# A change to a kernel

A Trainium2 kernel in raw Bass. Each change is traced through the code before it is run; then its result is given, and at the end why.

## The inputs

From the reference program:

~~~python
D_MODEL = 1024
BATCH = 1
SEQ = 256
DEPTH = 2
GRID_W = 64
CTX_LEN = 256
N_MIXERS = 4
Q_BLOCK = 128
ROPE_BASE = 10000.0
EPS = 1e-6
ADA_CHUNKS = 6
RET_HEADS = 4
RET_DK = D_MODEL // RET_HEADS
RET_DV = 2 * RET_DK
RET_CHUNK = 128
DIFF_HEADS = 8
DIFF_DH = D_MODEL // (2 * DIFF_HEADS)
DIFF_DV = 2 * DIFF_DH
NA_HEADS = 16
NA_DH = D_MODEL // NA_HEADS
NA_WIN_H = 8
NA_WIN_W = 16
MLA_HEADS = 16
MLA_Q_RANK = 256
MLA_KV_RANK = 128
MLA_NOPE = 64
MLA_ROPE = 32
MLA_V = 64
MLA_QK = MLA_NOPE + MLA_ROPE
FFN_HIDDEN = -(-8 * D_MODEL // (3 * 256)) * 256
N_MIXERS_2 = 2
D_FF = 4 * D_MODEL
CONV_WIDTH = 31
CONV_DIM = D_MODEL
MLSTM_INNER = 2 * D_MODEL
MLSTM_HEADS = 4
MLSTM_HEAD_DIM = MLSTM_INNER // MLSTM_HEADS
QKV_CONV_WIDTH = 5
CHUNK = 128
N_A = (DEPTH + 1) // 2
N_B = DEPTH // 2
ALPHA = (2 * DEPTH) ** 0.25
BETA = (8 * DEPTH) ** -0.25
LN_EPS = 1e-5
_drawn_inputs = setup_inputs
def setup_inputs(seed=0):
    out = dict(first_inputs(seed))
    for name, value in second_inputs(seed + 1).items():
        if name != "x":
            out[name + "_2"] = value
    return out
def setup_inputs(seed=0):
    import zlib
    import numpy as np
    out = dict(_drawn_inputs(seed))
    spreads = {}
    factors = {'ret_norm_g': 8.0,
     'diff_q_norm_g': 8.0,
     'diff_k_norm_g': 8.0,
     'diff_lambda': 8.0,
     'diff_subln_g': 24.052,
     'ada_b_2': 2.995,
     'conv_b_pw1_2': 8.0,
     'conv_b_dw_2': 8.0,
     'conv_ln_g_2': 35.719,
     'conv_ln_b_2': 41.824,
     'conv_b_pw2_2': 22.635,
     'ml_b_conv_2': 8.0,
     'ml_b_o_2': 26.115,
     'ml_gn_g_2': 28.546,
     'ml_skip_2': 28.586}
    for name, (base, spread) in spreads.items():
        noise = np.random.default_rng([zlib.crc32(name.encode()), seed]).standard_normal(out[name].shape)
        drawn = base * np.exp(spread * noise) if base else spread * noise
        out[name] = __import__('jax').numpy.asarray(drawn.astype(out[name].dtype))
    for name, factor in factors.items():
        out[name] = (out[name] * factor).astype(out[name].dtype)
    return out
~~~

## The kernel

This version passes the check below. Parts that the changes do not touch are left out, as marked.

~~~python
import math
from contextlib import ExitStack
import numpy as np
import concourse.bass as bass
from concourse import mybir
P = 128
D = 1024
LAT = 256
CTX = 256
TOK = LAT + CTX
DC = D // P
GRID_W = 64
RET_HEADS, RET_DK, RET_DV = 4, 256, 512
DIFF_HEADS, DIFF_DH, DIFF_DV = 8, 64, 128
# ... lines 15 to 24 left out
CONV_IN = CONV_ROWS * ROW_PADDED + CTX + 2 * CONV_PAD
CONV_OUT = CONV_IN - 2 * CONV_PAD
CONV_CTX = CONV_ROWS * ROW_PADDED
ML_INNER, ML_HEADS, ML_DH, ML_TAPS = 2048, 4, 512, 5
MLC = ML_INNER // P
ML_IN = LAT + CTX + 2 * (ML_TAPS - 1)
# ... lines 31 to 42 left out
FIRST = {}
# ... lines 44 to 60 left out
SLOTS = 4
LOOKAHEAD = SLOTS - 1
ADA_FIRST = 16
ADA_VECTOR = 11
# ... lines 65 to 75 left out
def program(nc, weights, ada, c_rows_d, x_t, ctx2_t, vecs_d, consts_d, ret_rope_d, ret_decay_d, diff_tab_d, lam_d,
# ... lines 77 to 84 left out
    with ctx:
# ... lines 86 to 88 left out
        K = 1024
# ... lines 90 to 92 left out
        X = at("x_res", [P, DC, TOK], 48 * K)
        H_AT, ARENA, TMP_AT, CONST_AT = 64 * K, 96 * K, 192 * K, 202 * K
        HHI = at("h_hi", [P, DC, TOK], H_AT, F32R)
        HLO = at("h_lo", [P, DC, TOK], H_AT + 16 * K, F32R)
        TMP = at("tmp", [P, 2560], TMP_AT)
# ... lines 98 to 171 left out
        ROWS = at("ml_rows", [36, 16, 512], ARENA + 32 * K)
        MPTS = [[at("ml_p_f0", [P, 4, LAT], TMP_AT), at("ml_p_b0", [P, 4, LAT], TMP_AT + 4 * K)],
                [at("ml_p_f1", [P, 4, LAT], ARENA + 56 * K), at("ml_p_b1", [P, 4, LAT], ARENA + 60 * K)]]
        def MPT(h, d):
            return MPTS[h % 2][d][:, :, :]
# ... lines 177 to 180 left out
        COLS_AT = 4 * 512
        M_COLS, M_TRI = TMP[:, COLS_AT:COLS_AT + 48], TMP[:, COLS_AT + 256:COLS_AT + 512]
# ... lines 183 to 192 left out
        o_by_head = o_spill.rearrange("p t (d h n) -> p t d h n", d=2, h=ML_HEADS)
        PS = [ctx.enter_context(nc.psum_tensor(f"bank{i}", [P, 512], F32)) for i in range(8)]
        sems = {}
        def S(name):
            if name not in sems:
                sems[name] = ctx.enter_context(nc.semaphore(name))
            return sems[name]
# ... lines 200 to 206 left out
        STREAMS = ((0, slice(0, LAT)), (1, slice(LAT, TOK)))
# ... lines 208 to 241 left out
        def _(sp):
# ... lines 243 to 259 left out
            def load_phase(ph, n_ada=0, g0=0, area=None, goes_on=False, at_tile=0):
                n0 = FIRST[ph] + SLOTS + LOOKAHEAD + at_tile
# ... lines 262 to 265 left out
                def step(t, s, with_ada):
                    slot = (n0 + s) % SLOTS
                    sp.wait_ge(S("w_lo_done"), t + (n0 + 1 - SLOTS))
                    sp.dma_start(RAW[:, slot, :], weights[t + n0]).then_inc(raw_full[slot], 16)
# ... lines 270 to 288 left out
            sp.dma_start(x_spill, X[:, :, :]).then_inc(S("stored"), 16)
# ... lines 290 to 297 left out
            sp.dma_start(X[:, :, :], x_spill).then_inc(S("x_back"), 16)
# ... lines 299 to 315 left out
            sp.dma_start(out_d, X[:, :, 0:LAT]).then_inc(S("stored"), 16)
            sp.wait_ge(S("stored"), 48)
        @block.gpsimd
        def _(pool):
            pool.dma_start(VECS[:, :], vecs_d).then_inc(S("vecs_in"), 16)
            pool.dma_start(X[:, :, :], x_t).then_inc(S("x_in"), 16)
# ... lines 322 to 358 left out
            pool.dma_start(X[:, :, LAT:TOK], ctx2_t).then_inc(S("x_in"), 16)
# ... lines 360 to 382 left out
            pool.dma_start(X[:, 0:3, LAT:TOK], w_gate_d).then_inc(S("ml_tables_in"), 16)
# ... lines 384 to 396 left out
            pool.dma_start(ROWS[0:36, 10, :], sel_d).then_inc(S("v_back"), 16)
            pool.wait_ge(S("rows_done"), 1)
            pool.dma_start(tmp(4)[:, 256:512], consts_d[2:4].rearrange("a p n -> p a n")).then_inc(S("tri_in"), 16)
            pool.wait_ge(S("rb_copy"), 8)
            for g in range(2):
                pool.wait_ge(S(f"o_spilled{g}"), 32)
            for h in range(ML_HEADS):
# ... lines 404 to 407 left out
            pool.wait_ge(S("ml_scores_done"), ML_HEADS)
# ... lines 409 to 416 left out
        def _(pe):
# ... lines 418 to 474 left out
                        last = split_mm(PS[o][:, 0:T], w(slot, o * P, P), (hi[:, k, 0:T], lo[:, k, 0:T]),
                                        k == 0, k == n - 1)
                        if k == n - 1 and o < DC - 1:
                            last.then_inc(S("bank_done"), 1)
                    last.then_inc(S("tile_done"), 1)
            def gemm_tokens(ph, group, n_k, hi, lo, n_t, bank0, first_wait):
                g0 = FIRST[ph] + group * n_k
                for k in range(n_k):
                    slot = (g0 + k) % SLOTS
                    pe.wait_ge(S("w_lo_done"), g0 + k + 1)
                    for t in range(n_t):
                        tok = slice(t * P, (t + 1) * P)
                        for half in range(2):
                            if k == 0:
                                first_wait(2 * t + half)
                            last = split_mm(PS[bank0 + 2 * t + half][:, :], (hi[:, k, tok], lo[:, k, tok]),
                                            w(slot, half * 512, 512), k == 0, k == n_k - 1)
                            if k == n_k - 1 and (t, half) != (n_t - 1, 1):
                                last.then_inc(S("bank_done"), 1)
                    last.then_inc(S("tile_done"), 1)
            def square_sums(q, T, bank):
                for c in range(DC):
                    pe.wait_ge(S("sq_done"), q * DC + c + 1)
                    mm(PS[bank][:, 0:T], ONES[:, :], tmp(3 + c % 2, T), start=c == 0, stop=c == DC - 1)\
                        .then_inc(S("sq_used"), 1)
            def feature_sums(z, T, ready, ready_base, bank):
                for c in range(DC):
                    pe.wait_ge(S(ready), ready_base + c + 1)
                    last = mm(PS[bank][:, 0:T], ONES[:, :], z[:, c, 0:T], start=c == 0, stop=c == DC - 1)
                last.then_inc(S("ln_sum_done"), 1)
            pe.wait_ge(S("consts_in"), 48)
            square_sums(0, TOK, 0)
            pe.wait_ge(S("silu_c_done"), 1)
            for n in range(ADA_VECTOR, ADA_FIRST):
                pe.wait_ge(S(f"ada_first{n // 4}"), 16 * 4)
                col = 2 * (n - ADA_VECTOR)
                for k in range(DC):
                    last = mm(PS[7][:, col:col + 2], ADA_RAW[:, n, k * P:(k + 1) * P], vec("c_cols", 2 * k, 2),
                              start=k == 0, stop=k == DC - 1)
            last.then_inc(S("ada_pe_done"), 1)
            pe.wait_ge(S("var_done"), 1)
            gemm_rows("ret_qk", TOK, 0, ["qk_free"], 16)
            for grp in range(2):
                def rv_free(b, grp=grp):
                    if grp == 0:
                        pe.wait_ge(S("qk_free"), 8 + 8 + b + 1)
                    elif b == 0:
                        pe.wait_ge(S("v_free"), 8)
                gemm_tokens("ret_v", grp, 8, HHI, HLO, 4, 0, rv_free)
            pe.wait_ge(S("v_free"), 16)
# ... lines 525 to 531 stand in the diff
                    for j in range(2):
                        for d in range(2):
                            last = mm(PS[b][:, j * LAT:(j + 1) * LAT],
# ... lines 535 to 540 stand in the diff
                        pe.wait_ge(S("on_done"), 4 * (h - 1) + t + 1)
                    i0 = (t % 2) * P
                    keys = ((0, 0), (1, 1), (2, 2), (3, 3)) if t < 2 else ((4, 2), (5, 3))
                    for n, (a, v) in enumerate(keys):
                        last = mm(PS[3 + t][:, :], ATT[:, a, i0:i0 + P], RV[:, v, 512 * h:512 * (h + 1)],
                                  start=n == 0, stop=n == len(keys) - 1)
# ... lines 547 to 552 stand in the diff
                        pe.wait_ge(S("ret_y_done"), 4 * h + t)
                    for f in range(4):
                        last = nc.tensor.transpose(PS[7][:, f * P:(f + 1) * P], ON[:, t % 2, f * P:(f + 1) * P],
                                                   IDENT[:, :])
                    last.then_inc(S("on_t_done"), 1)
            pe.wait_ge(S("ret_y_done"), 16)
            gemm_cols("ret_out", TOK, YHI, YLO, "ret_y_lo_done", 0)
            def ffn(layer, T, q, m, xbase, in_free):
                pe.wait_ge(S("x_upd"), xbase - DC + 1)
                square_sums(q, T, 0)
                pe.wait_ge(S("var_done"), q + 1)
                gemm_rows(f"ffn{layer}_in", T, m, in_free)
                for name in in_free:
                    pe.wait_ge(S(name), 4 + 22)
                fhi, flo = (FHI, FLO) if layer == 0 else (FHI1, FLO1)
                gemm_cols(f"ffn{layer}_out", T, fhi, flo, "f_lo_done", FFN_C * layer)
            ffn(0, TOK, 1, 1, 8, ["ffn0_a_free", "ffn0_g_free"])
            pe.wait_ge(S("x_upd"), 16 - DC + 1)
            square_sums(2, TOK, 0)
            pe.wait_ge(S("var_done"), 3)
            g0 = FIRST["diff_qk"]
            for t in range(16 + 3):
                if t == 0:
                    for a in range(LOOKAHEAD):
                        pe.wait_ge(S("w_lo_done"), g0 + a + 1)
                    for k in range(DC):
                        pe.wait_ge(S("h_lo_done"), 2 * DC + k + 1)
                        for a in range(LOOKAHEAD):
                            last = split_mm(PS[a][:, :], w((g0 + a) % SLOTS, k * P, P), (HHI[:, k, :], HLO[:, k, :]),
                                            k == 0, k == DC - 1)
                            if k == DC - 1:
                                last.then_inc(S("tile_done"), 1)
                elif LOOKAHEAD <= t < 16:
                    T = TOK if t < 8 else LAT
                    slot = (g0 + t) % SLOTS
                    pe.wait_ge(S("w_lo_done"), g0 + t + 1)
                    if t >= 4:
                        pe.wait_ge(S("dqk_raw"), t - 3)
                    for k in range(DC):
                        last = split_mm(PS[t % 4][:, 0:T], w(slot, k * P, P), (HHI[:, k, 0:T], HLO[:, k, 0:T]),
                                        k == 0, k == DC - 1)
                    last.then_inc(S("tile_done"), 1)
                u = t - 1
                if u == 0:
                    pe.wait_ge(S("diff_tab_in"), 32)
                if 0 <= u < 16:
                    T = TOK if u < 8 else LAT
                    pe.wait_ge(S("dqk_sq"), u + 1)
                    if u >= 2:
# ... lines 602 to 621 left out
            for u in range(16 + 3):
                if u < 16:
# ... lines 624 to 626 left out
                    for m in range(2):
                        part = slice(64 * m, 64 * (m + 1))
                        mm(PS[2 * (u % 2) + m][:, :], DQ[part, h, t * P:(t + 1) * P], DK[part, h, :],
# ... lines 630 to 662 left out
            def conv_taps(t):
# ... lines 664 to 668 left out
                for out0, rows, in0, pitch, n in ((0, CONV_ROWS, 0, ROW_PADDED, GRID_W), (LAT, 1, CONV_CTX, CTX, CTX)):
# ... lines 670 to 681 left out
            def mlp(j, T, q, m, xbase):
                feature_sums(X, T, "x_upd", xbase, 0)
# ... lines 684 to 690 left out
                feature_sums(X, T, "x_upd", xbase + 16, 0)
# ... lines 692 to 705 left out
            def gate_part(part, f):
                return X[:, part, LAT + 16 * f:LAT + 16 * f + 16]
# ... lines 708 to 731 left out
                    pe.wait_ge(S("w_lo_done"), g0 + k + 1)
                    pe.wait_ge(S("xc_lo_done"), k + 1)
                    for o in range(DC):
                        last = split_mm(PS[o][:, :], w(slot, o * P, P), (XMHI[:, k, :], XMLO[:, k, :]),
                                        k == 0, k == MLC - 1)
                        if k == MLC - 1 and o < DC - 1:
                            last.then_inc(S("bank_done"), 1)
                    last.then_inc(S("tile_done"), 1)
                pe.wait_ge(S(kdone), 8 * (grp + 1))
            for grp in range(2):
                gemm_inner("ml_q", grp, 0, "q_done")
                for c in range(DC):
                    wg = gate_part(0, 8 * grp + c)
                    mm(PS[0][0:16, 0:LAT], wg, MQ[:, 8 * grp + c, :], start=c == 0, stop=c == DC - 1)\
                        .then_inc(S("gate_mm"), 1)
                for c in range(DC):
                    wg = gate_part(0, 8 * grp + c)
                    mm(PS[0][0:16, LAT:TOK], wg, MQC[:, c, :], start=c == 0, stop=c == DC - 1)\
                        .then_inc(S("gate_mm"), 1)
                pe.wait_ge(S("gate_acc"), 2 + grp)
            for grp in range(2):
                gemm_inner("ml_k", grp, 0, "k_done")
                for c in range(DC):
                    mm(PS[0][0:16, :], gate_part(1, 8 * grp + c), MK[:, 8 * grp + c, :], start=c == 0, stop=c == DC - 1)\
                        .then_inc(S("gate_mm"), 1)
                pe.wait_ge(S("gate_acc"), 4 + grp)
            def ml_scores(h):
                if h >= 2:
                    pe.wait_ge(S("ml_p"), 4 * (h - 1))
                for j in range(4):
                    for d in range(4):
                        last = mm(PS[2 * (h % 2) + j // 2][:, (j % 2) * LAT:(j % 2 + 1) * LAT],
                                  MK[:, 4 * h + d, j * P:(j + 1) * P], MQ[:, 4 * h + d, :],
                                  start=d == 0, stop=d == 3)
                last.then_inc(S("ml_scores_done"), 1)
            for g in range(2):
                mm(PS[4 + g][0:36, :], vec("gate_sel", 36 * g, 36)[0:16, :], tmp(4)[0:16, :], start=True, stop=True)\
                    .then_inc(S("gate_rows"), 1)
            for h in range(2):
                ml_scores(h)
            pe.wait_ge(S("rows_done"), 1)
            for d in range(2):
                part = slice(32 * d, 32 * d + 4)
                for j in range(6):
                    if d:
                        row = ROWS[part, 12 if j < 4 else 14, (j % 4) * P:(j % 4 + 1) * P]
                    else:
                        a = (CTX if j < 2 or j >= 4 else 0) + (j % 2) * P
                        row = ROWS[part, 5 if j < 4 else 6, a:a + P]
                    last = mm(PS[4 + 3 * d][:, (d * 6 + j) * 4:(d * 6 + j) * 4 + 4], row, IDENT[part, part],
# ... lines 782 to 792 stand in the diff
                       start=True, stop=True).then_inc(S("rb_mm"), 1)
            pe.wait_ge(S("rb_copy"), 8)
            pe.wait_ge(S("ml_cols_copy"), 1)
            for h in range(ML_HEADS):
                parts = [(d, t, [j for j in range(4) if j >= 2 or (j <= t if d == 0 else j >= t)])
                         for d in range(2) for t in range(2)]
                pe.wait_ge(S("ml_p"), 4 * h + 4)
                if h >= 2:
                    pe.wait_ge(S("ml_h_done"), 4 * (h - 1))
                for n, (d, t, keys) in enumerate(parts):
                    for i, j in enumerate(keys):
                        last = mm(PS[4 + h % 2][:, n:n + 1], MPT(h, d)[:, j, t * P:(t + 1) * P], ONES[:, 0:1],
                                  start=i == 0, stop=i == len(keys) - 1)
                last.then_inc(S("ml_den"), 1)
                for n, (d, t, keys) in enumerate(parts):
                    m = 4 * h + n
                    if m >= 2:
                        pe.wait_ge(S("ml_h_done"), m - 1)
                    for i, j in enumerate(keys):
                        last = mm(PS[6 + n % 2][:, :], MPT(h, d)[:, j, t * P:(t + 1) * P],
                                  MV2[:, j, 512 * h:512 * (h + 1)], start=i == 0, stop=i == len(keys) - 1)
                    last.then_inc(S("ml_num"), 1)
                if h + 2 < ML_HEADS:
                    ml_scores(h + 2)
            pe.wait_ge(S("hn_done"), 8)
            for f in range(MLC):
                if f >= 4:
                    pe.wait_ge(S("ml_y_done"), f - 3)
                for t in range(2):
                    last = nc.tensor.transpose(PS[f % 4][:, t * P:(t + 1) * P], MH[:, t, f * P:(f + 1) * P],
                                               IDENT[:, :])
                last.then_inc(S("hn_tr"), 1)
            pe.wait_ge(S("ml_y_done"), 16)
            gemm_cols("down", LAT, MYHI, MYLO, "ml_y_lo", 0)
            mlp(1, LAT, 7, 7, 32 + 8 + 16)
        @block.scalar
        def _(act):
            def f(out, in_, func, **kw):
                return nc.scalar.activation(out, in_, func, **kw)
            own = Chain(act, S("act_own"))
            def hi(n, slot, first=False):
                act.wait_ge(raw_full[slot], raw_full_value(n, slot))
                if not first:
                    act.wait_ge(S("tile_done"), n - LOOKAHEAD)
                f(WHI[:, slot, :], RAW[:, slot, :], ACT.Copy).then_inc(S("w_hi_done"), 1)
            def hi_ahead(ph, t, s):
                n0 = FIRST[ph] + LOOKAHEAD
                hi(t + n0, (n0 + s) % SLOTS, first=isinstance(t, int) and t + n0 < SLOTS)
            def weights_only(ph):
                tiles(act, COUNT[ph], SLOTS, lambda t, i, s: hi_ahead(ph, t, s))
# ... lines 843 to 851 left out
            def h_hi(m, T):
                for c in range(DC):
                    act.wait_ge(S("raw_done"), m * DC + c + 1)
                    f(HHI[:, c, 0:T], hbuf(c, T), ACT.Copy).then_inc(S("h_hi_done"), 1)
            def log_sigmoid(q, a, e, u, l):
                act.wait_ge(S("ls_abs"), q + 1)
                f(e, a, ACT.Exp, scale=-1.0).then_inc(S("ls_exp"), 1)
# ... lines 859 to 865 left out
            for c in range(DC):
                if c >= 2:
                    act.wait_ge(S("sq_used"), c - 1)
                f(tmp(3 + c % 2), X[:, c, :], ACT.Square).then_inc(S("sq_done"), 1)
# ... lines 870 to 878 left out
            for grp in range(2):
                for k in range(8):
                    hi_ahead("ret_v", 8 * grp + k, 8 * grp + k)
                for b in range(1, 8, 2):
                    bank_ready(act, "ret_v", b, grp)
                    f(RV[:, b // 2, 1024 * grp + 512:1024 * grp + 1024], PS[b][:, :], ACT.Copy)\
# ... lines 885 to 893 left out
            for h in range(RET_HEADS):
                if h:
                    act.wait_ge(S("decay_used"), h)
                for n, (table, col) in enumerate(((0, h), (1, 4 + h), (4, h), (5, 4 + h))):
                    last = f(tmp(n), DECAY_E[:, table, :], ACT.Exp, scale=LG[:, col:col + 1])
# ... lines 899 to 910 left out
            for c in range(16):
                f(YHI[:, c, :], RG[:, c, :], ACT.Copy).then_inc(S("ret_y_hi_done"), 1)
            weights_only("ret_out")
            def ffn(layer, T, q, m, x0):
                squares(q, T, X, "x_upd", x0)
# ... lines 916 to 918 left out
                def tile(t, i, s):
# ... lines 920 to 925 left out
                    else:
                        act.wait_ge(S(f"ffn{layer}_g_free"), p + 5)
                        f(fhi[:, p, 0:T], tmp(s // 2 % 2, T), ACT.Copy).then_inc(S("f_hi_done"), 1)
# ... lines 929 to 931 left out
            squares(2, TOK, X, "x_upd", 8)
            h_hi(2, TOK)
            for t in range(16 + 3):
                if t < 16:
# ... lines 936 to 943 left out
                    f(DRAWB[:, t % 4, 0:T], PS[t % 4][:, 0:T], ACT.Copy).then_inc(S("dqk_raw"), 1)
# ... lines 945 to 951 left out
            for b in range(1, 8, 2):
                bank_ready(act, "diff_v", b)
                f(DV[:, b // 2, 512:1024], PS[b][:, :], ACT.Copy).then_inc(S("v_free"), 1)
            act.wait_ge(S("lam_dot"), 1)
            f(DCOL[:, 2:4], DCOL[:, 2:4], ACT.Exp).then_inc(S("lam_exp"), 1)
            scale = DIFF_DH ** -0.5
            for u in range(16 + 2):
                if u < 16:
                    for m in range(2):
                        col = 4 + 2 * (u % 2) + m
# ... lines 962 to 964 left out
                        f(DE[:, u % 2, m, :], PS[2 * (u % 2) + m][:, :], ACT.Exp, scale=scale,
                          bias=DCOL[:, col:col + 1], accum_out=DCOL[:, col + 4:col + 5]).then_inc(S("d_exp"), 1)
                a = u - 2
                if 0 <= a < 16:
# ... lines 969 to 971 left out
                    f(DPT[:, a % 2, :], PS[4 + a % 2][:, :], ACT.Copy).then_inc(S("d_pt"), 1)
# ... lines 973 to 982 left out
            for h in range(DIFF_HEADS):
                act.wait_ge(S("do_norm"), h + 1)
                f(DOHI[:, h, :], DO[:, h, :], ACT.Copy).then_inc(S("do_hi_done"), 1)
# ... lines 986 to 988 left out
            def conv_z(p):
# ... lines 990 to 994 left out
                f(CZ[:, p, LAT:TOK], acc[:, CONV_CTX:CONV_CTX + CTX], ACT.Identity, bias=vec("b_dw", p))\
                    .then_inc(S("conv_z_done"), 1)
            def conv_diag(p):
                if p >= 2:
                    act.wait_ge(S("conv_pe_done"), p - 1)
                for j in range(PE_TAPS):
                    last = f(CDIAG[:, p % 2, j, :], IDENT[:, :], ACT.Copy, scale=vec("w_dw", p * CONV_W + DVE_TAPS + j))
                last.then_inc(S("conv_diag_done"), 1)
            conv_diag(0)
            for t in range(16):
# ... lines 1005 to 1011 left out
                else:
                    act.wait_ge(S("pw1_a_free"), 4 + p + 1)
                    for j in range(POOL_TAPS):
# ... lines 1015 to 1019 left out
                        f(CTAP[:, n % TAP_RING, :], CIN[:, p, tap:tap + CONV_OUT], ACT.Copy,
# ... lines 1021 to 1027 left out
            for c in range(DC):
# ... lines 1029 to 1032 left out
                f(HHI[:, c, :], tmp(c % 2), ACT.Copy).then_inc(S("cz_hi_done"), 1)
            weights_only("pw2")
            def mlp(j, T, q, m, ln):
                squares(q, T, X, "z_centered", ln * DC)
# ... lines 1037 to 1048 left out
                squares(q + 1, T, X, "z_centered", (ln + 1) * DC)
            mlp(0, TOK, 5, 5, 1)
            h_hi(6, TOK)
            def up_x(t, i, s):
                hi_ahead("up_x", t, s)
                act.wait_ge(S("tile_done"), t + (FIRST["up_x"] + 1))
                f(XMHI[:, t, :], PS[s][:, :], ACT.Copy).then_inc(S("up_hi_done"), 1)
# ... lines 1056 to 1061 left out
            for grp in range(2):
                for k in range(16):
                    hi_ahead("ml_v", 16 * grp + k, 16 * grp + k)
                for b in range(1, 8, 2):
                    bank_ready(act, "ml_v", b, grp)
                    f(MV[:, b // 2, 1024 * grp + 512:1024 * grp + 1024], PS[b][:, :], ACT.Copy)\
                        .then_inc(S("v_done"), 1)
            for c in range(MLC):
                act.wait_ge(S("vt_tr"), c + 1)
                if c >= 2:
                    act.wait_ge(S("gate_mm"), c - 1)
                f(tmp(c % 2), PS[1 + c % 2][:, :], ACT.Copy).then_inc(S("vt_done"), 1)
            def x_conv(k):
                act.wait_ge(S("mconv_done"), k + 1)
                f(XC[:, k, 0:LAT], M_ACC[:, 0:LAT], ACT.Silu, bias=vec("ml_b_conv", k))
                f(XC[:, k, LAT:TOK], M_ACC[:, ML_CTX:ML_CTX + CTX], ACT.Silu, bias=vec("ml_b_conv", k))\
                    .then_inc(S("xc_done"), 1)
            act.wait_ge(S("v_spilled"), 16)
            for g in range(4):
                for k in range(16):
                    t = 16 * g + k
                    hi_ahead("ml_o", t, t)
                    if t % 4 == 3:
                        x_conv(t // 4)
                for n in range(4):
                    t, half = n // 2, n % 2
                    o = MOG[:, g % 2, t, half * 512:(half + 1) * 512]
                    act.wait_ge(S("o_add"), 4 * g + n + 1)
                    f(o, o, ACT.Sigmoid).then_inc(S("o_done"), 1)
            act.wait_ge(S("tile_done"), FIRST["ml_q"])
            for k in range(-2, 32):
                if k >= 0:
                    hi_ahead("ml_q", k, k)
                if k + 2 < MLC:
                    f(XMHI[:, k + 2, :], XC[:, k + 2, :], ACT.Copy).then_inc(S("xc_hi_done"), 1)
                if k >= 0 and k % MLC == MLC - 1:
                    grp = k // MLC
                    if grp:
                        act.wait_ge(S("gate_mm"), 32)
                    else:
                        for g in range(2):
                            act.wait_ge(S(f"o_spilled{g}"), 32)
                    for o in range(1, DC, 2):
                        bank_ready(act, "ml_q", o, grp)
                        f(MQ[:, 8 * grp + o, :], PS[o][:, 0:LAT], ACT.Copy)
                        f(MQC[:, o, :], PS[o][:, LAT:TOK], ACT.Copy).then_inc(S("q_done"), 1)
            for grp in range(2):
                for k in range(MLC):
                    hi_ahead("ml_k", MLC * grp + k, MLC * grp + k)
                for o in range(1, DC, 2):
# ... lines 1112 to 1129 stand in the diff
            for h in range(ML_HEADS):
                z = MH[:, 0, 512 * h:512 * (h + 1)]
                f(z, z, ACT.Identity, scale=GN_RSTD[:, h:h + 1], bias=GN_NMR[:, h:h + 1]).then_inc(S("hn_done"), 1)
            for c in range(MLC):
                act.wait_ge(S("ml_y_raw"), c + 1)
                f(MYHI[:, c, :], tmp(c % 4, LAT), ACT.Copy).then_inc(S("ml_y_hi"), 1)
            weights_only("down")
            mlp(1, LAT, 7, 7, 3)
        @block.vector
        def _(dve):
            V = nc.vector
            own = Chain(dve, S("dve_own"))
            def lo(n, slot):
                dve.wait_ge(S("w_hi_done"), n + 1)
                V.tensor_tensor(WLO[:, slot, :], RAW[:, slot, :], WHI[:, slot, :].bitcast(F32), SUB)\
                    .then_inc(S("w_lo_done"), 1)
            def lo_ahead(ph, t, s):
                n0 = FIRST[ph] + LOOKAHEAD
                lo(t + n0, (n0 + s) % SLOTS)
            def ada_product(a, tile, area):
                junk, _, rows = area
                for st in range(2):
                    ins = V.scalar_tensor_tensor(junk[:, :] if st == 0 else tile, tile, 1.0, rows[:, st, :], MUL, MUL,
                                                 accum_out=MOD[:, bass.ds(a * 2 + st, 1)])
                return ins
            def ada_tile(t, i, s, body, g0, area):
                dve.wait_ge(ada_full[s % 2], i * (8 * body) + 16 * ((g0 + s) // 2 + 1))
                if g0 or not isinstance(t, int) or t:
                    dve.wait_ge(S("ada_used"), t + g0)
                ada_product(t + (g0 + ADA_FIRST), area[1][:, s % 2, :], area).then_inc(S("ada_used"), 1)
            def ada_finish(a0, a1):
                for st in range(2):
                    own(V.tensor_tensor(MOD[:, 2 * a0 + st:2 * a1:2], MOD[:, 2 * a0 + st:2 * a1:2],
                                        vec("ada_b", a0, a1 - a0), ADD))
                for a in range(a0, a1, DC):
                    if a // DC % 6 in (1, 4):
                        own(V.tensor_scalar(MOD[:, 2 * a:2 * (a + DC)], MOD[:, 2 * a:2 * (a + DC)], 1.0, None, ADD))
            def rows_back(n):
                dve.wait_ge(S("c_rows_back"), 16 * n)
            def weights_only(ph, n_ada=0, g0=0, area=None):
                def both(t, i, s):
                    lo_ahead(ph, t, s)
                    ada_tile(t, i, s, SLOTS, g0, area)
                tiles(dve, n_ada, SLOTS, both)
                tiles(dve, COUNT[ph] - n_ada, SLOTS, lambda t, i, s: lo_ahead(ph, t + n_ada, s + n_ada))
            def variance(q, T, bank, eps):
                dve.wait_ge(S("sq_used"), DC * (q + 1))
                V.tensor_scalar(tmp(2, T), PS[bank][:, 0:T], 1.0 / D, eps, MUL, ADD).then_inc(S("var_done"), 1)
                dve.wait_ge(S("std_done"), q + 1)
                own(V.reciprocal(tmp(2, T), tmp(2, T)))
            def modulate(m, T, scale, shift, normed=True):
                for c in range(-1, DC):
# ... lines 1182 to 1184 left out
                    if normed and n < DC:
                        V.tensor_tensor(hbuf(n, T), X[:, n, 0:T], tmp(2, T), MUL).then_inc(S("dve_own"), 1)
# ... lines 1187 to 1189 left out
                    src = X[:, c, :]
# ... lines 1191 to 1198 left out
            def residual(ph, T, layer, gate, x0):
                for o in range(DC):
                    bank_ready(dve, ph, o)
                    for st, cols in streams(T):
                        last = V.scalar_tensor_tensor(X[:, o, cols], PS[o][:, cols], mod(layer, gate, o, st),
                                                      X[:, o, cols], MUL, ADD)
# ... lines 1205 to 1271 left out
            for h in range(RET_HEADS):
# ... lines 1273 to 1388 left out
            own(V.reduce_sum(DCOL[:, 2:3], DLAM[:, 0:64], AX.X))
            V.reduce_sum(DCOL[:, 3:4], DLAM[:, 128:192], AX.X).then_inc(S("lam_dot"), 1)
# ... lines 1391 to 1395 left out
            for u in range(16 + 3):
                if u < 16:
                    if u >= 2:
                        dve.wait_ge(S("d_exp"), 2 * (u - 1))
                    for m in range(2):
                        col = 4 + 2 * (u % 2) + m
                        dve.wait_ge(S("d_score"), 2 * u + m + 1)
                        own(V.reduce_max(DCOL[:, col + 12:col + 13], PS[2 * (u % 2) + m][:, :], AX.X))
                        V.tensor_scalar(DCOL[:, col:col + 1], DCOL[:, col + 12:col + 13], -scale, None, MUL)\
# ... lines 1405 to 1441 left out
            def conv_sum(p):
# ... lines 1443 to 1448 left out
                V.tensor_tensor(acc0[:, CONV_CTX:CONV_CTX + CTX], acc0[:, CONV_CTX:CONV_CTX + CTX],
                                PS[2 * p % 8][:, LAT:TOK], ADD).then_inc(S("conv_acc_done"), 1)
            for t in range(16):
# ... lines 1452 to 1461 left out
                V.scalar_tensor_tensor(CIN[:, p, CONV_CTX + CONV_PAD:CONV_CTX + CONV_PAD + CTX], ps[:, LAT:TOK],
# ... lines 1463 to 1490 left out
            for c in range(DC):
                for st, cols in STREAMS:
                    g = mod(2, 2, c, st)
                    own(V.tensor_tensor(FUSE[:, 0:1], vec("b_pw2", c), g, MUL))
                    last = V.tensor_scalar(X[:, c, cols], X[:, c, cols], ALPHA, FUSE[:, 0:1], MUL, ADD)
# ... lines 1496 to 1498 left out
            def norm_x(ln, q, T, g, b, j):
                layer_norm(ln, q, T, X)
                for c in range(DC):
                    last = V.tensor_tensor(X[:, c, 0:T], X[:, c, 0:T], tmp(2, T), MUL)
                own(last)
                for c in range(DC):
                    V.tensor_scalar(X[:, c, 0:T], X[:, c, 0:T], vec(g, 8 * j + c), vec(b, 8 * j + c), MUL, ADD)\
                        .then_inc(S("x_final"), 1)
            def norm_modulate(ln, q, m, T, g, b, j, layer, first, keep):
# ... lines 1508 to 1518 left out
                layer_norm(ln, q, T, X)
                modulate(m, T, lambda c, st: f_gain[:, 2 * c + st:2 * c + st + 1],
                         lambda c, st: f_bias[:, 2 * c + st:2 * c + st + 1])
                for c in range(DC):
                    last = V.tensor_tensor(X[:, c, 0:keep], X[:, c, 0:keep], tmp(2, keep), MUL)
                own(last)
                for c in range(DC):
                    last = V.tensor_scalar(X[:, c, 0:keep], X[:, c, 0:keep], a_gain[:, c:c + 1], a_bias[:, c:c + 1],
# ... lines 1527 to 1584 left out
            def conv_chunk(k):
                for dst, cols in ((2, slice(0, LAT)), (ML_CTX + 2, slice(LAT, TOK))):
# ... lines 1587 to 1612 left out
            for grp in range(2):
                for k in range(-2 if grp == 0 else 0, MLC):
                    if k >= 0:
                        lo_ahead("ml_q", MLC * grp + k, MLC * grp + k)
                    if grp == 0 and k + 2 < MLC:
                        dve.wait_ge(S("xc_hi_done"), k + 3)
                        V.tensor_tensor(XMLO[:, k + 2, :], XC[:, k + 2, :], XMHI[:, k + 2, :].bitcast(F32), SUB)\
                            .then_inc(S("xc_lo_done"), 1)
                if grp == 0:
                    for g in range(2):
                        dve.wait_ge(S(f"o_spilled{g}"), 32)
                else:
                    dve.wait_ge(S("gate_mm"), 32)
                for o in range(0, DC, 2):
                    bank_ready(dve, "ml_q", o, grp)
                    V.tensor_copy(MQ[:, 8 * grp + o, :], PS[o][:, 0:LAT])
                    V.tensor_copy(MQC[:, o, :], PS[o][:, LAT:TOK]).then_inc(S("q_done"), 1)
                gate_add(1 + grp, 16 + 16 * (grp + 1))
                if grp == 0:
                    for k in range(MLC):
                        last = V.tensor_scalar(XCL[:, k, :], XC[:, k, 0:LAT], vec("skip", k), None, MUL)
                    own(last)
            for grp in range(2):
                for k in range(MLC):
                    lo_ahead("ml_k", MLC * grp + k, MLC * grp + k)
                for o in range(0, DC, 2):
                    bank_ready(dve, "ml_k", o, grp)
                    V.tensor_copy(MK[:, 8 * grp + o, :], PS[o][:, :]).then_inc(S("k_done"), 1)
                gate_add(3 + grp, 48 + 8 * (grp + 1))
            def R(i):
                return ROWS[0:36, i, :]
            BACK = slice(32, 36)
            dve.wait_ge(S("gate_rows"), 2)
            own(V.memset(R(11), 0.0))
            for g, dst in ((0, R(0)), (1, R(2))):
                V.tensor_copy(dst[:, 0:CTX], PS[4 + g][0:36, LAT:TOK])
                own(V.tensor_copy(dst[:, CTX:TOK], PS[4 + g][0:36, 0:LAT]))
                own(V.tensor_copy(dst[BACK, :], PS[4 + g][BACK, ::-1]))
            log_sigmoid(1, R(2), R(4), R(5), R(6), R(7), R(8), R(4))
            own(V.tensor_tensor_scan(R(8), R(4), R(11), 0.0, ADD, ADD))
            own(V.tensor_tensor(R(5), R(0), R(8), SUB))
            own(V.tensor_tensor_scan(R(9), R(5), R(5), 0.0, MAX, MAX))
            own(V.tensor_tensor(R(6), R(8), R(9), ADD))
            V.tensor_scalar(R(6), R(6), -1.0, None, MUL)
            own(V.tensor_scalar(R(9), R(9), -1.0, None, MUL))
            V.tensor_copy(ROWS[BACK, 12, :], ROWS[BACK, 5, ::-1])
            V.tensor_copy(ROWS[BACK, 14, 0:LAT], ROWS[BACK, 6, ::-1][:, 0:LAT])
            V.tensor_copy(ROWS[BACK, 14, LAT:TOK], ROWS[BACK, 9, ::-1][:, 0:LAT]).then_inc(S("rows_done"), 1)
            dve.wait_ge(S("ml_cols"), 2)
# ... lines 1662 to 1677 stand in the diff
                for d in range(2):
                    dve.wait_ge(S("ml_exp"), 2 * h + d + 1)
                    for t in range(2):
                        diag = MPT(h, d)[:, t, t * P:(t + 1) * P]
                        last = V.tensor_tensor(diag, diag, M_TRI[:, d * P:(d + 1) * P], MUL)
                    own(last)
                    dve.wait_ge(S("ml_scores_done"), h + 1)
                    for b in range(2):
                        p_b = MPT(h, d)[:, 2 * b:2 * b + 2, :].rearrange("p a n -> p (a n)")
                        V.scalar_tensor_tensor(p_b, PS[2 * (h % 2) + b][:, :], ML_DH ** -0.5, p_b, MUL, MUL)\
                            .then_inc(S("ml_p"), 1)
            def ml_out(h):
                den = PS[4 + h % 2][:, 0:4]
                exp_m = M_COLS.rearrange("p (d j h) -> p d j h", d=2, j=6)[:, :, 4:6, h]
                dve.wait_ge(S("ml_den"), h + 1)
                own(V.tensor_scalar(M_NEG, den, -1.0, None, MUL))
                own(V.tensor_tensor(M_DEN, den, M_NEG, MAX))
                own(V.tensor_tensor(M_DEN.rearrange("p (d t) -> p d t", d=2), M_DEN.rearrange("p (d t) -> p d t", d=2),
                                    exp_m, MAX))
                own(V.reciprocal(M_DEN, M_DEN))
                dve.wait_ge(S("o_back"), 16 * (h + 1))
                for d in range(2):
                    for t in range(2):
                        n = 2 * d + t
                        dst = MH[:, t, 512 * h:512 * (h + 1)] if d == 0 else MO2[:, t, 1, :]
                        dve.wait_ge(S("ml_num"), 4 * h + n + 1)
                        V.scalar_tensor_tensor(dst, PS[6 + n % 2][:, :], M_DEN[:, n:n + 1], MO2[:, t, d, :], MUL, MUL)\
                            .then_inc(S("ml_h_done"), 1)
                dve.wait_ge(S("ml_h_done"), 4 * h + 4)
                for t in range(2):
                    hs = MH[:, t, 512 * h:512 * (h + 1)]
                    V.tensor_tensor(hs, hs, MO2[:, t, 1, :], ADD).then_inc(S("head_done"), 1)
                for t in range(2):
                    r = t * ML_HEADS + h
                    dve.wait_ge(S("head_done"), 2 * h + t + 1)
                    last = V.bn_stats(GN_STATS[:, 6 * r:6 * r + 6], MH[:, t, 512 * h:512 * (h + 1)])
                own(last)
                for t in range(2):
                    r = t * ML_HEADS + h
# ... lines 1717 to 1723 stand in the diff
                    ml_out(h - 1)
                    if h + 1 < ML_HEADS:
                        ml_args(h + 1)
            ml_out(ML_HEADS - 1)
            V.tensor_scalar(GN_VAR, GN_AGGR[:, 1:16:2], LN_EPS, None, ADD).then_inc(S("ret_var"), 1)
            dve.wait_ge(S("ret_std"), 17)
            own(V.reciprocal(GN_RSTD, GN_VAR))
            V.scalar_tensor_tensor(GN_NMR, GN_AGGR[:, 0:16:2], -1.0, GN_RSTD, MUL, MUL).then_inc(S("ret_nmr"), 1)
            dve.wait_ge(S("ret_nmr"), 17)
            for h in range(ML_HEADS):
                z, r = MH[:, 1, 512 * h:512 * (h + 1)], ML_HEADS + h
                V.tensor_scalar(z, z, GN_RSTD[:, r:r + 1], GN_NMR[:, r:r + 1], MUL, ADD).then_inc(S("hn_done"), 1)
            dve.wait_ge(S("z_back"), 16)
            for c in range(MLC):
                y = tmp(c % 4, LAT)
                if c >= 4:
                    dve.wait_ge(S("ml_y_lo"), c - 3)
                dve.wait_ge(S("hn_tr"), c + 1)
                V.scalar_tensor_tensor(y, PS[c % 4][:, 0:LAT], vec("gn_g", c), XCL[:, c, :], MUL, ADD)\
                    .then_inc(S("ml_y_done"), 1)
                dve.wait_ge(S("ml_y_done"), c + 1)
                V.tensor_tensor(y, y, MZ2[:, c, :], MUL).then_inc(S("ml_y_raw"), 1)
            weights_only("down")
            residual("down", LAT, 3, 2, 56)
            mlp(1, LAT, 7, 7, 3, 64)
def _rope_angles(quarter):
    inv = np.power(np.float32(10000.0), -np.arange(quarter, dtype=np.float32) / np.float32(quarter))
    pos = np.arange(LAT)
    row = (pos // GRID_W).astype(np.float32)
    col = (pos % GRID_W).astype(np.float32)
    return row[None, :] * inv[:, None], col[None, :] * inv[:, None]
def _constants():
    f32 = np.float32
    p = np.arange(P)
    ident = np.eye(P, dtype=f32)
    ones = np.ones((P, P), f32)
    tri_f = (p[None, :] >= p[:, None]).astype(f32)
    tri_b = (p[None, :] <= p[:, None]).astype(f32)
    consts = np.stack([ident, ones, tri_f, tri_b])
    ret_rope = np.zeros((P, 2, 2, LAT), f32)
    for par, ang in enumerate(_rope_angles(RET_DK // 4)):
        ret_rope[:, 0, par] = np.cos(np.concatenate([ang, ang]))
        ret_rope[:, 1, par] = np.sin(np.concatenate([ang, -ang]))
    j = (np.arange(2) * P)[None, :, None] + p[:, None, None]
    i = np.arange(LAT)[None, None, :]
    ret_decay = np.stack([np.maximum(i - j, 0), np.maximum(j - i, 0), i >= j, i <= j,
                          CTX + i - j, LAT - i + j], axis=1).astype(f32).reshape(P, 6, 512)
    row, col = _rope_angles(DIFF_DH // 4)
    ang = np.concatenate([row, row, col, col] * 2)
# ... lines 1773 to 1780 left out
    sel = np.zeros((36, ML_HEADS * P), f32)
    for d in range(2):
        sel[32 * d:32 * d + ML_HEADS] = np.repeat(np.eye(ML_HEADS, dtype=f32), P, axis=1)
# ... lines 1784 to 1794 left out
def kernel(**inputs):
# ... lines 1796 to 1828 left out
    for h in range(ML_HEADS):
# ... lines 1830 to 1875 left out
~~~

## The check

Each version is built for the chip and then run in the instruction-level simulator with its race detector on. The run must end, and the outputs must be finite and agree with the reference within bounds. A version can fail by a data race, a semaphore race, a deadlock, NaN or inf, wrong values, a read of memory that it has not written, or a refusal by the build. The simulator fills memory that was never written with NaN and refuses most reads of bytes that still belong to an earlier tile. The race detector takes semaphore waits and drains, with what follows from them, as order. Queue order serves between TensorE's matmuls and transposes, except in the row-tile case below; on another engine it does not order a compute instruction's write after an earlier compute instruction's read, whatever the distance. It also counts as data races, when nothing orders them, two engines on one PSUM bank and 32-partition quadrant, reads included; two matmuls from different row tiles of one tiling mode into one bank and quadrant; and two Pool instructions in which different Q7 cores both read or both write the same 16 partitions, the cores being counted from each operand's start partition. A wait on an engine's compute instruction covers its earlier compute instructions. Most reads of SBUF or PSUM bytes last written under another tensor's name are refused, padding included.

## Change 1, to the kernel above

~~~diff
--- before.py
+++ after.py
@@ -525,7 +525,7 @@
             gemm_rows("ret_g", TOK, 0, ["rg_free"])
             pe.wait_ge(S("rg_free"), 8 + 16)
             pe.wait_ge(S("qk_rope_done"), 16)
-            for h in range(RET_HEADS):
+            def ret_scores(h):
                 if h:
                     pe.wait_ge(S("att_done"), 3 * h)
                 for b, (key0, q0) in enumerate(((0, 0), (LAT, 0), (LAT, LAT))):
@@ -535,6 +535,8 @@
                                       QK[:, 8 + 2 * h + d, key0 + j * P:key0 + (j + 1) * P],
                                       QK[:, 2 * h + d, q0:q0 + LAT], start=d == 0, stop=d == 1)
                     last.then_inc(S("score_done"), 1)
+            ret_scores(0)
+            for h in range(RET_HEADS):
                 def ret_values(t):
                     pe.wait_ge(S("att_done"), 3 * h + (2 if t < 2 else 3))
                     if h:
@@ -547,6 +549,8 @@
                     last.then_inc(S("ret_o_done"), 1)
                 for t in range(4):
                     ret_values(t)
+                if h + 1 < RET_HEADS:
+                    ret_scores(h + 1)
                 for t in range(4):
                     pe.wait_ge(S("on_done"), 4 * h + t + 1)
                     if h or t:
@@ -782,11 +786,11 @@
                               start=True, stop=True)
                 last.then_inc(S("ml_cols"), 1)
             pe.wait_ge(S("v_back"), 32)
-            for d in range(2):
-                part = slice(32 * d, 32 * d + 4)
-                row = ROWS[part, 14, LAT:2 * LAT] if d else ROWS[part, 9, CTX:TOK]
-                for h in range(ML_HEADS):
-                    n = d * 4 + h
+            for h in range(ML_HEADS):
+                for d in range(2):
+                    part = slice(32 * d, 32 * d + 4)
+                    row = ROWS[part, 14, LAT:2 * LAT] if d else ROWS[part, 9, CTX:TOK]
+                    n = 2 * h + d
                     if n >= 2:
                         pe.wait_ge(S("rb_copy"), n - 1)
                     mm(PS[5 + n % 2][:, 0:LAT], ROWS[part, 10, h * P:(h + 1) * P], row,
@@ -1112,18 +1116,26 @@
                     bank_ready(act, "ml_k", o, grp)
                     f(MK[:, 8 * grp + o, :], PS[o][:, :], ACT.Copy).then_inc(S("k_done"), 1)
             log_sigmoid(1, ROWS[0:36, 4, :], ROWS[0:36, 5, :], ROWS[0:36, 6, :], ROWS[0:36, 7, :])
-            for n in range(8):
-                act.wait_ge(S("rb_mm"), n + 1)
-                f(X[:, n, LAT:TOK], PS[5 + n % 2][:, 0:LAT], ACT.Copy).then_inc(S("rb_copy"), 1)
+            def rb_copies(n0, n1):
+                for n in range(n0, n1):
+                    act.wait_ge(S("rb_mm"), n + 1)
+                    f(X[:, n, LAT:TOK], PS[5 + n % 2][:, 0:LAT], ACT.Copy).then_inc(S("rb_copy"), 1)
+            def ml_exps(h, d):
+                act.wait_ge(S("ml_arg"), 2 * h + d + 1)
+                f(MPT(h, d), MPT(h, d), ACT.Exp).then_inc(S("ml_exp"), 1)
+            rb_copies(0, 4)
+            ml_exps(0, 0)
+            rb_copies(4, 6)
+            ml_exps(0, 1)
+            rb_copies(6, 8)
             act.wait_ge(S("ml_cols_copy"), 1)
             for d in range(2):
                 a = (d * 6 + 4) * 4
                 last = f(M_COLS[:, a:a + 8], M_COLS[:, a:a + 8], ACT.Exp)
             last.then_inc(S("exp_m_done"), 1)
-            for h in range(ML_HEADS):
+            for h in range(1, ML_HEADS):
                 for d in range(2):
-                    act.wait_ge(S("ml_arg"), 2 * h + d + 1)
-                    f(MPT(h, d), MPT(h, d), ACT.Exp).then_inc(S("ml_exp"), 1)
+                    ml_exps(h, d)
             act.wait_ge(S("ret_var"), 17)
             f(GN_VAR, GN_VAR, ACT.Sqrt).then_inc(S("ret_std"), 1)
             act.wait_ge(S("ret_nmr"), 17)
@@ -1662,16 +1674,14 @@
             V.tensor_copy(M_COLS[:, 0:24], PS[4][:, 0:24])
             V.tensor_copy(M_COLS[:, 24:48], PS[7][:, 24:48]).then_inc(S("ml_cols_copy"), 1)
             dve.wait_ge(S("ml_cols_copy"), 1)
-            dve.wait_ge(S("exp_m_done"), 1)
-            dve.wait_ge(S("rb_copy"), 8)
-            dve.wait_ge(S("tri_in"), 16)
             def ml_args(h):
                 if h >= 2:
                     dve.wait_ge(S("ml_num"), 4 * (h - 1))
                 for d in range(2):
+                    dve.wait_ge(S("rb_copy"), 2 * h + d + 1)
                     for j in range(4):
                         col = (d * 6 + j) * 4 + h
-                        last = V.tensor_scalar(MPT(h, d)[:, j, :], X[:, d * 4 + h, LAT:TOK], M_COLS[:, col:col + 1],
+                        last = V.tensor_scalar(MPT(h, d)[:, j, :], X[:, 2 * h + d, LAT:TOK], M_COLS[:, col:col + 1],
                                                0.0, ADD, MIN)
                     last.then_inc(S("ml_arg"), 1)
             def ml_probs(h):
@@ -1717,7 +1727,10 @@
                     last = V.bn_aggr(GN_AGGR[:, 2 * r:2 * r + 2], GN_STATS[:, 6 * r:6 * r + 6])
                 own(last)
             ml_args(0)
+            dve.wait_ge(S("tri_in"), 16)
+            dve.wait_ge(S("rb_copy"), 8)
             ml_args(1)
+            dve.wait_ge(S("exp_m_done"), 1)
             for h in range(ML_HEADS):
                 ml_probs(h)
                 if h:
~~~

### Trace

1. The hunks in order.
   - Hunk 1 (PE): the retention score matmuls become `ret_scores(h)`, and `ret_scores(0)` runs before the loop. It touches banks 0 to 2, `QK`, `att_done` and `score_done`.
   - Hunk 2 (PE): `ret_scores(h + 1)` now sits between `ret_values` of head h and the transposes of head h.
   - Hunk 3 (PE): the eight `rb_mm` matmuls run head outside, direction inside, with `n = 2 * h + d` (banks 5 and 6, `ROWS` rows 9, 10, 14).
   - Hunk 4 (ACT): `rb_copies` is split 4/2/2 with `ml_exps(0, 0)` and `ml_exps(0, 1)` between. The later exps start at h = 1.
   - Hunk 5 (DVE): three waits leave the head of the block, a wait `rb_copy >= 2 * h + d + 1` enters, and the X index becomes `2 * h + d`.
   - Hunk 6 (DVE): the `tri_in` and `rb_copy >= 8` waits follow `ml_args(0)`, and `exp_m_done` follows `ml_args(1)`.

2. Can hunks 1 and 2 stall PE? PE order is now scores 0, values 0, scores 1, transposes 0, values 1, and so on. `ret_scores(1)` waits `att_done >= 3`. `ret_values(2)` of head 0 already waited `att_done >= 3*0 + 3`. At h = 2, `ret_scores(3)` waits 9, which `ret_values` of head 2 met as 3*2+3. At h = 3 the guard stops the call. The hoist therefore waits for nothing that has not arrived. The function takes h as a parameter, so key index `8 + 2*h + d` follows the new head.

3. Are banks 0 to 2 free when the hoisted scores write them? They hold head h's scores, whose consumer raises `att_done` to 3h+3, and that is the wait. Values use banks 3 to 6 and transposes bank 7, so normalisation reads running at the same time are on other banks.

4. What order did the old position give through `score_done`? Before, `score_done` of head h+1 followed the transposes of head h, and now it does not. A consumer released by it writes `ATT` for head h+1. `ATT` is read by `ret_values(h)`, which still precedes the scores on PE; the Trainium skill states that MATMULs start and complete in program order. The transposes read `ON` and `IDENT`, and new `ON` data is computed from banks 3 to 6, whose `ret_o_done` for head h+1 still comes after the transposes of head h. The consumer lines are left out, but a rewrite of `ON` that depends on the new values keeps that order. Bank 7 keeps its own wait, `ret_y_done >= 4 * h + t`. Nothing printed opens here.

5. Hunk 3, counts. n runs 0..7: (h0,d0), (h0,d1), (h1,d0) up to (h3,d1). Bank `5 + n % 2` is 5 for d = 0 and 6 for d = 1. At n = 2 the wait is `rb_copy >= 1`, meaning copy 0 has left bank 5. At n = 7 it is 6, meaning copy 5 has left bank 6. Row tiles now alternate (partitions 0..3, then 32..35), which would matter in a shared bank. Bank 5 only sees partition 0 operands and bank 6 only partition 32 ones, so adjacent matmuls never share a bank. The earlier `gate_rows` use of bank 5 is closed by `rows_done`, raised after DVE copied it. The ml_cols matmuls are in banks 4 and 7.

6. Hunk 3, mapping. ACT writes `X[:, n, LAT:TOK]` from the same n, and DVE reads `X[:, 2 * h + d, LAT:TOK]`. For h = 2, d = 1 both name index 5. The printed reader of these rows changed with the writer. Each read waits for `rb_copy >= n + 1`, exactly copy n.

7. Does the interleaving deadlock? ACT copies 0..3: PE needs `rb_copy` 1 and 2 for n = 2 and 3, which copies 0 and 1 supply. Then ACT waits `ml_arg >= 1`. DVE reaches `ml_args(0)` after `ml_cols >= 2` and its own `ml_cols_copy`; PE's ml_cols matmuls precede the rb ones. DVE needs `rb_copy` 1 then 2, while the count is 4. `ml_arg` reaches 2 with no further ACT work. ACT goes on: copies 4 and 5 need PE n = 5 with `rb_copy >= 4`, met. `ml_exps(0, 1)` needs `ml_arg` 2, met. Copies 6 and 7 need `rb_copy` 5 and 6, met. DVE then waits `tri_in`, issued by Pool after `rows_done` and before Pool's `rb_copy >= 8`, so that has no loop.

8. Does `exp_m_done` come after something waiting on DVE? ACT raises it after copy 7 and `ml_cols_copy`, before `ml_exps(1, 0)`. DVE waits for it after `ml_args(1)`. ACT needs `ml_arg` 3 and 4 only afterwards, and both come from `ml_args(1)`. `ml_exp` keeps the sequence 1..8 matching `2 * h + d + 1`.

9. `ml_args` now overlaps the ACT exps on `M_COLS`. ACT rewrites columns 16..23 (d = 0) and 40..47 (d = 1). DVE reads `(d*6+j)*4+h` with j < 4: 0..15 and 24..39. These are disjoint. The exponentiated columns are read in `ml_out`, after the `exp_m_done` wait.

10. Does an early `ml_args` write land on live bytes? `MPTS[0]` is TMP_AT to TMP_AT+8K, floats 0..2047; `M_COLS` starts at 2048 and the tri DMA target at 2304, so both stay clear. PE's earlier tmp(0) and tmp(1) reads include the v gate products, covered by DVE's later `gate_mm` waits. `MPTS[1]` is harder: `ROWS` begins at ARENA+32K with 2K per row, so ARENA+56K..60K is rows 12 and 13, and 60K..64K is rows 14 and 15. PE reads row 14 in every d = 1 rb matmul, up to n = 7. `ml_args(1)` alone writes there first, and the new `dve.wait_ge(S("rb_copy"), 8)` stands directly before it. Copy 7 implies rb matmul 7. Row 12 is read only by ml_cols matmuls, covered by `ml_cols >= 2`.

11. Removed waits and other readers. `M_TRI` is read only in `ml_probs`, after `tri_in`. `ml_args(2)` rewrites `MPTS[0]` after `ml_num >= 4`, and its exps were already awaited in `ml_probs(0)`. PE's reuse of banks 4 to 7 for den and num still follows `rb_copy >= 8` and `ml_cols_copy >= 1`. Only ACT increments `rb_copy`, in one sequence, so no wait has two possible suppliers. Operand shapes and engines are unchanged.

12. Weighing: no printed line yields a cycle, a stale index or an unordered pair. The riskiest new access is `ml_args(1)` writing over `ROWS` rows 12 to 15, closed by the `rb_copy >= 8` wait before it. The remaining uncertainty is in the left-out retention consumers, where the hoist removes only an order after the transposes of the previous head. The forecast is that the version passes.

Verdict before the run: it passes the check (chance of passing: 91 in 100).

### Result

The version passed the check.

## Why change 1 passed

A near version failed with a data race:

~~~text
RaceCondition: Single-core race (core 0)
READ(ml_rows_132) without proper synchronization with prior op WRITE(ml_p_b1_136) which is DVE instruction #2303, but this READ is only synchronized with DVE instructions through #2287.
Prior Instruction I-26969 : DVE TensorScalarPtr out=[dt.float32@ml_p_b1_136_set+256:[[1024, 128], [1, 256]]] in=[dt.float32@x_res_52_set+1792:[[4096, 128], [1, 256]], dt.float32@tmp_55_set+2077:[[2560, 128], [1, 1]], 0] op0=AluOpType.add reverse0=False op1=AluOpType.min reverse1=False apply_transpose=False is_tensor_scalar_addr=False is_scalar_tensor_tensor=False is_tensor_tensor_scan=False negate_second_output=False 
[cut]
~~~

From that version to this one:

~~~diff
--- before.py
+++ after.py
@@ -1729,4 +1729,5 @@
             ml_args(0)
             dve.wait_ge(S("tri_in"), 16)
+            dve.wait_ge(S("rb_copy"), 8)
             ml_args(1)
             dve.wait_ge(S("exp_m_done"), 1)
~~~

The riskiest place is `ml_args(1)`. `MPTS[1][1]` lies at `ARENA + 60 * K`. `ROWS` starts at `ARENA + 32 * K` with 2 KiB per row, so row 14 covers the first 2 KiB of that buffer. Every `rb_mm` matmul with d = 1 reads `ROWS[part, 14, LAT:2 * LAT]`, the last at n = 7.

Before the change, `rb_copy >= 8` stood ahead of both `ml_args` calls. The change moves it behind `ml_args(0)`, whose target in `TMP` does not overlap `ROWS`, and keeps it ahead of `ml_args(1)`. Copy 7 waits for `rb_mm >= 8`, so all the row reads have ended.

The near version lacks that line. Its only remaining `rb_copy` wait for h = 1, d = 1 is `2 * h + d + 1`, which is 4. That leaves matmuls 5 and 7 uncovered. The message fits: x_res offset 1792 is 3 * 512 + 256, so n = 3; tmp offset 2077 is `M_COLS` column 29, so d = 1, j = 1, h = 1. Output offset 256 is the second half of row 14, the bytes those matmuls read. The reader is likely one of those two, since the message names only `ml_rows_132`.

The deciding rule is the message's: a read and a write of the same bytes by two engines need a wait between them. The addresses come from the code.

On a chip. No chip run of this version is shown, and a pass in the simulator leaves that open.

The trace in hindsight. The forecast was right. Step 10 decided it: it placed rows 12 to 15 under `MPTS[1]` and closed the write with `rb_copy >= 8`. The near run confirms that overlap and that wait.

Step 1 is false in its labels. It writes "Hunk 3 (PE): the eight `rb_mm` matmuls", but that is the fourth of seven printed hunks, and its hunks 4, 5 and 6 are the fifth, sixth and seventh. The contents it describes are correct.

The semaphore counts in steps 5 to 8 and the columns in step 9 recompute as written. Step 4 rested partly on left-out retention consumers, and the pass settles that doubt in the simulator.

To carry over. When a full-count wait is moved or split into per-item waits, compute the byte range of each later write and check that the smaller count still covers the last read of any tensor sharing those bytes under another name.
